# A change to a kernel

A Trainium2 kernel in raw Bass. Each change is traced through the code before it is run; then its result is given, and at the end why.

## The inputs

From the reference program:

~~~python
D_MODEL = 1024
BATCH = 1
SEQ = 1024
DEPTH = 1
DEC_BATCH = 8
DEC_SEQ = 1
PAST_LEN = 256
PAGE_SIZE = 128
SSM_INNER = 2 * D_MODEL
SSM_HEAD_DIM = 64
SSM_HEADS = SSM_INNER // SSM_HEAD_DIM
SSM_GROUPS = 4
SSM_STATE = 128
SSM_CONV = 4
SSM_CHUNK = 128
SSM_GN = SSM_GROUPS * SSM_STATE
SSM_CONV_DIM = SSM_INNER + 2 * SSM_GN
ATTN_HEAD_DIM = 64
ATTN_HEADS = D_MODEL // ATTN_HEAD_DIM
ATTN_KV_HEADS = 4
ATTN_WIDTH = ATTN_HEADS * ATTN_HEAD_DIM
IDX_HEADS = 4
IDX_DIM = 64
IDX_WEIGHT_SCALE = IDX_HEADS ** -0.5 * IDX_DIM ** -0.5
TOPK_MAX = 256
Q_BLOCK = 128
ROPE_THETA = 10000.0
FFN_HIDDEN = ((8 * D_MODEL + 3 * 256 - 1) // (3 * 256)) * 256
NORM_EPS = 1e-6
IN_SPLITS = (SSM_INNER, SSM_INNER, SSM_GN, SSM_GN, SSM_HEADS,
             ATTN_WIDTH, ATTN_KV_HEADS * ATTN_HEAD_DIM, ATTN_KV_HEADS * ATTN_HEAD_DIM,
             IDX_HEADS * IDX_DIM, IDX_DIM, IDX_HEADS, D_MODEL, D_MODEL)
IN_DIM = sum(IN_SPLITS)
kernel_name = 'ssd_dsa_gated_hybrid_step'
~~~

The reference program's inputs, by name, type and shape:

~~~text
x_prompt: float32 [1, 1024, 1024]
x_sample: float32 [8, 1, 1024]
cache_k: float32 [1, 20, 128, 4, 64]
cache_v: float32 [1, 20, 128, 4, 64]
cache_kidx: float32 [1, 20, 128, 64]
state_conv: float32 [1, 8, 3, 3072]
state_ssm: float32 [1, 8, 32, 64, 128]
page_table: int32 [8, 2]
c_prompt: float32 [1, 1024]
c_sample: float32 [8, 1024]
w_ada: float32 [1, 1024, 6144]
b_ada: float32 [1, 6144]
norm1_g: float32 [1, 1024]
w_in: float32 [1, 1024, 9060]
conv_w: float32 [1, 4, 3072]
conv_b: float32 [1, 3072]
dt_bias: float32 [1, 32]
a_log: float32 [1, 32]
d_skip: float32 [1, 32]
ssm_norm_g: float32 [1, 2048]
w_proj_ssm: float32 [1, 2048, 1024]
w_proj_attn: float32 [1, 1024, 1024]
w_out: float32 [1, 1024, 1024]
norm2_g: float32 [1, 1024]
w_ffn_in: float32 [1, 1024, 5632]
w_ffn_out: float32 [1, 2816, 1024]
final_g: float32 [1024]
~~~

## The kernel

This version passes the check below. Parts that the changes do not touch are left out, as marked.

~~~python
from contextlib import ExitStack
import concourse.bass as bass
from concourse import mybir
F32 = mybir.dt.float32
F32R = mybir.dt.float32r
I32 = mybir.dt.int32
BF16 = mybir.dt.bfloat16
ALU = mybir.AluOpType
ACT = mybir.ActivationFunctionType
AX = mybir.AxisListType
P = 128
D = 1024
SEQ, DEC = 1024, 8
NT = SEQ + DEC
TT = SEQ // P
KB = D // P
TC, CW = 3, NT // 3
EPS = 1e-6
INNER, HEADS, HD, GROUPS, NST, CONV = 2048, 32, 64, 4, 128, 4
GW = INNER // GROUPS
GH = HEADS // GROUPS
XBC = INNER + 2 * GROUPS * NST
AH, KVH = 16, 4
IH = 4
# ... lines 25 to 34 left out
ATT_SCALE = HD ** -0.5
# ... lines 36 to 38 left out
RING = 3
# ... lines 40 to 44 left out
    slabs, span = [], {}
# ... lines 46 to 72 left out
def ring_landed(K, n):
    return K.landed[n % RING], 16 * sum(len(K.slabs[m]) for m in range(n % RING, n + 1, RING))
# ... lines 75 to 78 left out
        for place, src in K.slabs[n]:
            eng.dma_start(place(K.ring[:, n % RING, :]), src).then_inc(K.landed[n % RING], 16)
def slab_of(K, n, k=KB):
    return K.ring[:, n % RING, :].rearrange("p (k n) -> p k n", k=k)
def modulation(K):
    nc, A, ps = K.nc, K.A, K.ps
# ... lines 85 to 196 left out
    nc, ps = K.nc, K.ps
# ... lines 198 to 203 left out
        stat = sb("stat", [P, 4, 9])
# ... lines 205 to 279 left out
    nc, A, ps = K.nc, K.A, K.ps
# ... lines 281 to 289 left out
        gemm, out_of_ps = K.sem("qkv_in_psum"), K.sem("qkv_rows")
# ... lines 291 to 310 left out
        units = [(s, src, w, dst, h) for s in range(n_slabs) for src, w, dst in turns(s) for h in range(2)]
# ... lines 312 to 438 left out
    nc, A, ps = K.nc, K.A, K.ps
# ... lines 440 to 447 left out
        gemm, sig_done, sig_out = K.sem("gate_sums"), K.sem("gate_sigmoids"), [K.store_sem(f"gate_out{i}") for i in range(2)]
# ... lines 449 to 452 left out
        units = [(i, h) for i in range(2, TT) for h in range(IH)]
# ... lines 454 to 553 left out
def attend(K, T):
    nc, ps = K.nc, K.ps
    with ExitStack() as ctx:
# ... lines 557 to 598 left out
            def turn(n):
                i = tile(n)
                pe.wait_ge(probs, n + 1)
                for q in range(turn_groups(n), turn_groups(n) + (1 if i < 4 else 2)):
                    e = seen["prob", q]
                    bank_free(pe, e)
                    b0 = 4 * (q - turn_groups(n))
                    for b in range(b0, min(b0 + 4, i + 1)):
                        mm = nc.tensor.transpose(ps[:, 4 + e % 2, P * (b - b0):P * (b - b0) + P],
                                                 prob[:, n % 2, P * b:P * b + P], K.ident[:])
                    mm.then_inc(t_ps, 1)
# ... lines 610 to 671 left out
        def _(act):
            e = 0
            def move(upto):
                nonlocal e
                while e < upto:
# ... lines 677 to 685 left out
                    else:
                        act.wait_ge(y_ps, q + 1)
                        half = q % 2
# ... lines 689 to 691 left out
            def exp(n):
# ... lines 693 to 696 left out
                nc.scalar.activation(prob[:, n % 2, 0:L], prob[:, n % 2, 0:L], ACT.Exp, bias=nbias[:, n % 2:n % 2 + 1],
                                     scale=ATT_SCALE, accum_out=total[:, n % 2:n % 2 + 1]).then_inc(probs, 1)
# ... lines 699 to 703 left out
def attend_samples(K, T):
    nc, A, ps = K.nc, K.A, K.ps
    KP = 2
    with ExitStack() as ctx:
# ... lines 708 to 723 left out
        stat = sb("sstat", [P, 4])
# ... lines 725 to 735 left out
        def _(sp):
# ... lines 737 to 740 left out
            for cache, dst, done in (("cache_kidx", ipage, i_in), ("cache_k", kpage, k_in), ("cache_v", vpage, v_in)):
                n_pool = A[cache].shape[1]
                for b in range(DEC):
                    for j in range(NPAGE):
                        at = sp.value_load(pages[0:1, NPAGE * b + j:NPAGE * b + j + 1], min_val=0, max_val=n_pool - 1)
                        src = A[cache][0, bass.ds(at, 1)]
                        src = src.rearrange("a t d -> (a t) d" if cache == "cache_kidx" else "a t g d -> (a t) (g d)")
# ... lines 748 to 752 left out
        def _(pe):
            tr, mm = nc.tensor.transpose, nc.tensor.matmul
# ... lines 755 to 816 left out
        def _(act):
# ... lines 818 to 831 left out
            nc.scalar.activation(sp_[:], sp_[:], ACT.Exp, bias=stat[:, 1:2], scale=ATT_SCALE,
                                 accum_out=stat[:, 2:3]).then_inc(exp_done, 1)
        @block.vector
        def _(dve):
# ... lines 836 to 842 left out
            for p in range(KP):
                src = T.q_s[:, 512 * p:512 * p + 512].rearrange("b (g r d) -> b r g d", g=2, r=gq)
# ... lines 845 to 889 left out
            for p in range(KP):
                for g in range(2):
                    for odd in range(2):
                        kv = 2 * p + g
                        src = ps[HD * g:HD * g + HD, 6 + p, 0:P].rearrange("p (b k a o) -> p k a o b", k=KVH, a=2, o=2)
                        c = v.tensor_copy(T.qT[HD * odd:HD * odd + HD, 2 * kv:2 * kv + 2, SEQ:NT], src[:, kv, :, odd, :])
            c.then_inc(y_done, 1)
def steps(K, S):
    nc, A, ps = K.nc, K.A, K.ps
    NC = TT * HEADS
    W = NC + DEC
    with ExitStack() as ctx:
# ... lines 902 to 906 left out
        spread = sb("spread", [HEADS, 17])
# ... lines 908 to 917 left out
        def _(act):
            nc.scalar.activation(a_row[:], K.heads_row[:, 1, :], ACT.Exp).then_inc(a_done, 1)
            nc.scalar.activation(a_col[:], K.heads_col[:, 1:2], ACT.Exp).then_inc(a_done, 1)
            act.wait_ge(arg_ready, 1)
            nc.scalar.activation(e[:], e[:], ACT.Exp).then_inc(exp_done, 1)
            act.wait_ge(sdec_arg, 1)
            nc.scalar.activation(spread[:, 0:DEC], spread[:, 0:DEC], ACT.Exp).then_inc(sdec, 1)
            act.wait_ge(sums, 1)
            for bank, dst in ((0, S.e_acs[:].rearrange("p c h -> p (c h)")), (1, d_end[:]),
                              (2, S.c_dec[:].rearrange("p c h -> p (c h)"))):
                nc.scalar.activation(dst, ps[:, bank, 0:NC], ACT.Exp).then_inc(decays, 1)
        @block.tensor
        def _(pe):
            pe.wait_ge(dta_done, 1)
            dta = S.dta[:].rearrange("p c h -> p (c h)")
            nc.tensor.matmul(ps[:, 0, 0:NC], K.le[:], dta, start=True, stop=True)
            nc.tensor.matmul(ps[:, 1, 0:NC], K.gt[:], dta, start=True, stop=True)
            nc.tensor.matmul(ps[:, 2, 0:NC], K.ones[:], dta, start=True, stop=True).then_inc(sums, 1)
# ... lines 936 to 942 left out
        def _(dve):
# ... lines 944 to 969 left out
            v.tensor_tensor(S.dta[:], dt3, a_row[:].unsqueeze(1).to_broadcast([P, TT, HEADS]), ALU.mult).then_inc(dta_done, 1)
# ... lines 971 to 973 left out
            v.tensor_scalar(spread[:, 0:DEC], u[0:HEADS, NC:W], a_col[:], None, ALU.mult).then_inc(sdec_arg, 1)
# ... lines 975 to 980 left out
            link(v.tensor_copy(S.hx[:].rearrange("p b s -> p (b s)"), ps[:, 3, 0:17 * 16]))
def ssm(K, hT, S):
    nc, A, ps = K.nc, K.A, K.ps
    first = K.span["g0"][0]
    FBS = 6
    PW = CONV - 1 + NT
    with ExitStack() as ctx:
# ... lines 988 to 990 left out
        posts = sb("post", [P, 2, FBS, SEQ])
        z = sb("z", [P, TT, GW])
        tail = sb("tail", [P, FBS, 11])
        tail_rows = sb("tail_rows", [11, FBS, P])
        st_rows = sb("st_rows", [DEC * 3, FBS, P])
        wg = sb("wg", [P, 5, FBS])
        cx, ct = sb("cx", [P, FBS, DEC]), sb("ct", [P, FBS, DEC])
        zs, xdt_s = sb("zs", [P, 4, DEC]), sb("xdt_s", [P, 4, DEC])
        bc_diag = sb("bc_diag", [P, 2, 4, P])
        stt = sb("stt", [P, 4, 4, NST])
# ... lines 1001 to 1005 left out
        seg = sb("seg", [P, GH, P])
        m = sb("m", [P, 2, GH, P])
        xt, xdt, xw, xd = sb("xt", [P, GW]), sb("xdt", [P, 2, GW]), sb("xw", [P, 2, GW]), sb("xd", [P, 2, GW])
        y, ysq2 = sb("ssm_y", [P, 2, GW]), sb("ssm_ysq", [P, GW])
        state = sb("state", [P, GW])
        yT = sb("ssm_yT", [P, 2, 4, P])
        stat = sb("ssm_stat", [P, 4, 2])
        fin = sb("fin", [P, 4, P])
        gemm, pre_done, conv_done, post_done = K.sem("xbc_sums"), K.sem("pre_done"), K.sem("conv_done"), K.sem("post_done")
        conv_step, tails = K.sem("conv_step"), K.sem("tails_kept")
        z_ps, z_done, zs_ps, zs_done = K.sem("z_sums"), K.sem("z_done"), K.sem("zs_sums"), K.sem("zs_done")
        st_in, st_used = K.store_sem("conv_state_in"), K.sem("conv_state_turned")
        rows_ps, rows_done, rows_out = K.sem("tail_rows_in_psum"), K.sem("tail_rows_done"), K.store_sem("tail_rows_stored")
        cs_sum, cs_done = K.sem("sample_conv_sum"), K.sem("sample_conv_done")
        diag, bc_ps, bc_used = K.sem("bc_diag_done"), K.sem("bc_in_psum"), K.sem("bc_used")
        s_in, s_dec, s_new, s_out = K.store_sem("states_in"), K.sem("states_decayed"), K.sem("states_new"), K.store_sem("states_stored")
        sstep, ysq_done, yss_ps, yroot, yrooted = (K.sem(n) for n in (
            "sample_ssm_step", "ysq_done", "ysq_summed", "yroot_arg", "yroot_done"))
        seg_in, seg_ps, m_exp, m_done = K.sem("seg_in"), K.sem("seg_in_psum"), K.sem("m_exp"), K.sem("m_done")
        bcb_ps, cb_done, xt_ps, xt_done = K.sem("cb_b_in_psum"), K.sem("cb_b_done"), K.sem("xt_in_psum"), K.sem("xt_done")
        xdt_done, xw_done, xd_done = K.sem("xdt_done"), K.sem("xw_done"), K.sem("xd_done")
        yd_ps, yo_ps, sp_ps = K.sem("ydiag_in_psum"), K.sem("yoff_in_psum"), K.sem("state_in_psum")
        yo_done, s_scaled, s_done, yd_done = K.sem("yoff_done"), K.sem("state_decayed"), K.sem("state_done"), K.sem("ydiag_done")
        ystep, ygated, ysquared, ymean, yroot2, ynormed = (K.sem(n) for n in (
            "y_step", "y_gated", "y_squared", "y_mean", "y_root", "y_normed"))
        yT_ps, yT_done, yT_out = K.sem("ssm_yT_in_psum"), K.sem("ssm_yT_done"), [K.store_sem(f"ssm_yT_stored{i}") for i in range(2)]
        fin_ps, fin_done, fin_out = K.sem("final_in_psum"), K.sem("final_done"), K.store_sem("final_stored")
        old_out = K.store_sem("old_conv_rows_stored")
        block = ctx.enter_context(nc.Block())
        here = [3, 3, 2, 2, 2, 2, 2, 2]
        before = [sum(here[:c]) for c in range(TT + 1)]
        blocks_at = [[f for f in range(FBS) if before[c] < 3 * f + 3 <= before[c + 1]] for c in range(TT)]
        def feature(g, f):
# ... lines 1039 to 1082 stand in the diff
                    for k in range(2):
                        v.tensor_tensor(bc_diag[:, k], K.ident[:].unsqueeze(1).to_broadcast([P, 4, P]),
                                        cx[:, 4 + k, 4 * q:4 * q + 4].unsqueeze(2).to_broadcast([P, 4, P]), ALU.mult)\
                            .then_inc(diag, 1)
                    pool.wait_ge(s_in, 16 * 4 * (h + 1))
                    for b in range(4):
                        d = v.tensor_tensor(stt[:, b], stt[:, b],
# ... lines 1090 to 1114 stand in the diff
                        pool.wait_ge(yd_done, 2 * (n - 1))
                    xh = xt[:].rearrange("p (h d) -> p h d", d=HD)
                    def per_head(vec):
                        return vec.unsqueeze(2).to_broadcast([P, GH, HD])
                    v.tensor_tensor(xw[:, c % 2].rearrange("p (h d) -> p h d", d=HD), xh,
# ... lines 1120 to 1125 stand in the diff
                store(g, TT - 1)
# ... lines 1127 to 1138 stand in the diff
            def unit(g, j):
                f, c, u = j // TC, j % TC, FBS * TC * g + j
                if j % (2 * TC) == 0:
                    pe.wait_ge(*ring_landed(K, slab(g, f // 2)))
                if u >= 2:
                    pe.wait_ge(pre_done, u - 1)
                w = slab_of(K, slab(g, f // 2))
                for k in range(KB):
                    a = mm(ps[:, 6 + u % 2, 0:CW], w[:, k, P * (f % 2):P * (f % 2) + P],
                           hT[:, k, CW * c:CW * c + CW], start=(k == 0), stop=(k == KB - 1))
                a.then_inc(gemm, 1)
            def front(g, c):
                n = TT * g + c
                post = posts[:, g % 2]
                cols = slice(P * c, P * c + P)
                if c == 0:
# ... lines 1155 to 1160 stand in the diff
                tr(ps[:, 0, P:2 * P], post[:, 4, cols], K.ident[:])
                mm(ps[:, 0, 0:P], post[:, 4, cols], post[:, 5, cols], start=True, stop=True).then_inc(bcb_ps, 1)
                if n:
                    pe.wait_ge(xt_done, n)
                    pe.wait_ge(xdt_done, n)
                for j in range(4):
                    t = tr(ps[:, 3, P * j:P * j + P], post[:, j, cols], K.ident[:])
                t.then_inc(xt_ps, 1)
                pe.wait_ge(seg_in, n + 1)
                if n:
                    pe.wait_ge(m_exp, n)
                for half in range(2):
                    s = mm(ps[:, 1 + half, :], K.gt[:], seg[:, 4 * half:4 * half + 4, :].rearrange("p h l -> p (h l)"),
                           start=True, stop=True)
                s.then_inc(seg_ps, 1)
            def back(g, c):
                n = TT * g + c
                post = posts[:, g % 2]
                cols = slice(P * c, P * c + P)
                pe.wait_ge(m_done, n + 1)
                pe.wait_ge(xdt_done, n + 1)
                if n:
                    pe.wait_ge(yd_done, 2 * n)
                for r in range(GH):
                    d = mm(ps[:, 5, HD * r:HD * r + HD], m[:, c % 2, r, :], xdt[:, c % 2, HD * r:HD * r + HD],
                           start=True, stop=True)
                d.then_inc(yd_ps, 1)
                if c:
                    pe.wait_ge(s_done, n)
                    if n > 1:
                        pe.wait_ge(yo_done, n - g - 1)
                    mm(ps[:, 4, :], post[:, 5, cols], state[:], start=True, stop=True).then_inc(yo_ps, 1)
                pe.wait_ge(xw_done, n + 1)
                pe.wait_ge(cb_done, 2 * n + 2)
                ahead = n + 2 if c + 1 < TT else n + 1
                pe.wait_ge(xt_done, ahead)
                pe.wait_ge(xdt_done, ahead)
                if c == TT - 1:
                    pe.wait_ge(s_done, n)
                mm(ps[:, 3, :], btok[:, c % 2, :], xw[:, c % 2, :], start=True, stop=True).then_inc(sp_ps, 1)
            def turn(g, c):
                n = TT * g + c
                pe.wait_ge(ynormed, n + 1)
                pe.wait_ge(cb_done, 2 * min(n + 3, TT * (g + 1)))
                if c == TT - 1:
                    pe.wait_ge(yT_done, n)
# ... lines 1207 to 1261 stand in the diff
                a.then_inc(yss_ps, 1)
                pe.wait_ge(z_done, 16 * (g + 1))
                pe.wait_ge(zs_done, g + 1)
                pe.wait_ge(bc_used, 2 * (g + 1))
                pe.wait_ge(yroot, g + 1)
                front(g, 0)
                for c in range(TT):
                    if c + 1 < TT:
                        front(g, c + 1)
                    if g + 1 < GROUPS:
# ... lines 1272 to 1286 stand in the diff
            def silu(g, f):
                act.wait_ge(conv_done, FBS * g + f + 1)
                a.activation(posts[:, g % 2, f, :], posts[:, g % 2, f, :], ACT.Silu).then_inc(post_done, 1)
            def keep(g, j):
                f, c, u = j // TC, j % TC, FBS * TC * g + j
                act.wait_ge(gemm, u + 1)
                if c == 0 and FBS * g + f >= 2:
                    act.wait_ge(conv_done, FBS * g + f - 1)
                    act.wait_ge(tails, FBS * g + f - 1)
                a.copy(pre[:, f % 2, CONV - 1 + CW * c:CONV - 1 + CW * c + CW], ps[:, 6 + u % 2, 0:CW]).then_inc(pre_done, 1)
            for f in range(FBS):
                for c in range(TC):
                    keep(0, TC * f + c)
# ... lines 1300 to 1377 stand in the diff
            nconv, nss, ny = [0], [0], [0]
            def link(ins, sem, count):
                count[0] += 1
                ins.then_inc(sem, 1)
                dve.wait_ge(sem, count[0])
            nconv[0] = 1
            def convolve(g, f):
                b, post, src = feature(g, f), posts[:, g % 2, f, :], pre[:, f % 2, :]
                dve.wait_ge(pre_done, 18 * g + 3 * f + 3)
                if g == 0 and f == 0:
                    dve.wait_ge(conv_step, 1)
                if g and f == 0:
                    dve.wait_ge(rows_ps, g)
                v.tensor_copy(tail[:, f, :], src[:, SEQ:PW]).then_inc(tails, 1)
                link(v.tensor_scalar(post, src[:, 0:SEQ], K.vecs[:, b:b + 1], K.vecs[:, 96 + b:97 + b], ALU.mult, ALU.add),
                     conv_step, nconv)
                for i in range(1, CONV):
                    ins = v.scalar_tensor_tensor(post, src[:, i:i + SEQ], K.vecs[:, 24 * i + b:24 * i + b + 1], post,
                                                 ALU.mult, ALU.add)
                    if i < CONV - 1:
# ... lines 1398 to 1400 left out
            for f in range(FBS):
                convolve(0, f)
            for g in range(GROUPS):
                allv = K.vecs[:, 0:120].rearrange("p (i b) -> p i b", b=24)
# ... lines 1405 to 1407 left out
                dve.wait_ge(st_used, g + 1)
                dve.wait_ge(tails, FBS * (g + 1))
                if g:
                    dve.wait_ge(cs_done, g)
                def tap(i):
                    return wg[:, i, :].unsqueeze(2).to_broadcast([P, FBS, DEC])
                old = ps[:, 5, 0:24 * FBS].rearrange("p (f b j) -> p f b j", f=FBS, j=3)
                link(v.tensor_tensor(ct[:], tail[:, :, 3:11], tap(3), ALU.mult), sstep, nss)
                link(v.tensor_tensor(ct[:], ct[:], tap(4), ALU.add), sstep, nss)
                for i in range(3):
                    w8 = tmp[:, 0, 0, 0:FBS * DEC].rearrange("p (f b) -> p f b", f=FBS)
                    link(v.tensor_tensor(w8, old[:, :, :, i], tap(i), ALU.mult), sstep, nss)
                    ins = v.tensor_tensor(ct[:], ct[:], w8, ALU.add)
                    if i < 2:
                        link(ins, sstep, nss)
                    else:
                        ins.then_inc(cs_sum, 1)
                dve.wait_ge(cs_done, g + 1)
                hx = S.hx[:, 4 * g:4 * g + 4, :]
                link(v.tensor_tensor(xdt_s[:], cx[:, 0:4, :], hx[:, :, 8:16], ALU.mult), sstep, nss)
                for q in range(2):
                    h = 2 * g + q
                    dve.wait_ge(bc_ps, 2 * h + 2)
                    dve.wait_ge(s_dec, h + 1)
                    for b in range(0, 4, 2):
                        for i in (b, b + 1):
                            bb = ps[:, 6, P * i:P * i + P].unsqueeze(1).to_broadcast([P, 4, NST])
                            t = v.tensor_tensor(tmp[:, i % 2], bb,
                                                xdt_s[:, :, 4 * q + i].unsqueeze(2).to_broadcast([P, 4, NST]), ALU.mult)
# ... lines 1437 to 1440 left out
                    t.then_inc(s_new, 1)
                    dve.wait_ge(s_new, h + 1)
                    for b in range(0, 4, 2):
# ... lines 1444 to 1448 left out
                        else:
                            t.then_inc(bc_used, 1)
                            dve.wait_ge(bc_used, h + 1)
# ... lines 1452 to 1465 left out
                def heads(vec):
                    return vec.unsqueeze(2).to_broadcast([P, GH, HD])
                def front(c):
# ... lines 1469 to 1472 left out
                    v.tensor_tensor(cbm[:, c % 2, :], ps[:, 0, 0:P], K.le[:], ALU.mult).then_inc(cb_done, 1)
                    v.tensor_copy(btok[:, c % 2, :], ps[:, 0, P:2 * P]).then_inc(cb_done, 1)
                    dve.wait_ge(xt_ps, n + 1)
                    dve.wait_ge(xt_done, n + 1)
                    if n >= 2:
                        dve.wait_ge(yd_ps, n - 1)
                    v.tensor_tensor(xdt[:, c % 2, :].rearrange("p (h d) -> p h d", d=HD),
                                    ps[:, 3, :].rearrange("p (h d) -> p h d", d=HD),
                                    heads(S.dt[:, c, GH * g:GH * g + GH]), ALU.mult).then_inc(xdt_done, 1)
                    dve.wait_ge(m_exp, n + 1)
                    dve.wait_ge(cb_done, 2 * n + 2)
                    v.tensor_tensor(m[:, c % 2], m[:, c % 2], cbm[:, c % 2, :].unsqueeze(1).to_broadcast([P, GH, P]),
                                    ALU.mult).then_inc(m_done, 1)
                def back(c):
# ... lines 1487 to 1489 left out
                    dve.wait_ge(yd_ps, n + 1)
                    dve.wait_ge(xd_done, n + 1)
                    if n >= 2:
                        dve.wait_ge(yT_ps, n - 1)
                    v.tensor_tensor(yc, ps[:, 5, :], xd[:, c % 2, :], ALU.add).then_inc(yd_done, 2)
# ... lines 1495 to 1519 left out
                def scale(c):
# ... lines 1521 to 1534 left out
def second_slabs(A):
    slabs, span = [], {}
# ... lines 1537 to 1560 left out
        self.slabs, self.span = second_slabs(K.A)
# ... lines 1562 to 1564 left out
        self.landed = [kept("raw_slab_landed0"), kept("raw_slab_landed1")]
# ... lines 1566 to 1572 left out
        for at, src in parts:
# ... lines 1574 to 1602 left out
        mm = nc.tensor.matmul(out, al, bh, start=False, stop=(i == len(terms) - 1))
    return mm
def merge(K, W, merged):
    nc, A, ps = K.nc, K.A, K.ps
# ... lines 1607 to 1609 left out
    with ExitStack() as ctx:
# ... lines 1611 to 1618 left out
        gemm, freed, done = K.sem("m_sums"), K.sem("m_bank_free"), K.sem("m_done")
# ... lines 1620 to 1632 left out
        def _(act):
            def load(q):
# ... lines 1635 to 1638 left out
                src = A["s_ssm"][KB * s:KB * s + KB] if s < 2 else A["s_att"]
# ... lines 1640 to 1710 left out
def project_out(K, W, merged, source):
    nc, A, ps = K.nc, K.A, K.ps
    first = W.span["out"][0]
    with ExitStack() as ctx:
# ... lines 1715 to 1720 left out
        x_in, gate_in, gemm = K.sem("o_x_in"), K.sem("o_gate_in"), K.sem("o_sums")
# ... lines 1722 to 1781 left out
    nc, A, ps = K.nc, K.A, K.ps
    shift, scale = K.modT[:, 2, :, :], K.modT[:, 3, :, :]
# ... lines 1784 to 1789 left out
        stat = sb("stat", [P, 4, 9])
# ... lines 1791 to 1879 left out
    nc, A, ps = K.nc, K.A, K.ps
# ... lines 1881 to 1886 left out
        silu, prod = sb("f_silu", [P, 2, CW]), sb("f_prod", [P, 2, CW])
# ... lines 1888 to 1890 left out
        stat = sb("f_stat", [P, 4, 9])
# ... lines 1892 to 2006 left out
def program(nc, A):
    K = Chip()
    K.nc, K.A = nc, A
    K.slabs, K.span = weight_slabs(A)
    A["s_sig"] = nc.dram_tensor("s_sig", (2 * KB, P, NT), F32, kind="Internal").ap()
    A["s_att"] = nc.dram_tensor("s_att", (KB, P, NT), F32, kind="Internal").ap()
    A["s_ssm"] = nc.dram_tensor("s_ssm", (2 * KB, P, SEQ), F32, kind="Internal").ap()
    A["s_x1"] = nc.dram_tensor("s_x1", (NT, D), F32, kind="Internal").ap()
    A["s_gates"] = nc.dram_tensor("s_gates", (4, P, D), F32, kind="Internal").ap()
    with ExitStack() as ctx:
        def sb(name, shape, into=None):
            return (into or ctx).enter_context(nc.sbuf_tensor(name, shape, F32))
        K.lent = []
# ... lines 2020 to 2032 left out
        K.sem = lend
# ... lines 2034 to 2037 left out
        K.store_sem = stores.__getitem__
        K.ps = ctx.enter_context(nc.psum_tensor("ps", [P, 8, 512], F32))
        K.landed = [kept(f"slab_landed{i}") for i in range(RING)]
        K.ident_in, K.const_in = kept("ident_in"), kept("const_in")
        K.ident = sb("ident", [P, P])
        K.vecs = sb("vecs", [P, 152])
        K.modT = sb("modT", [P, 4, KB, 9])
        K.ysT = sb("ysT", [P, INNER // P, DEC])
# ... lines 2046 to 2048 left out
        with ExitStack() as first:
            K.ring = sb("ring", [P, RING, SLAB], first)
            K.le, K.gt, K.ones, K.diag_off = (sb(n, [P, P], first) for n in ("le", "gt", "ones", "diag_off"))
# ... lines 2052 to 2054 left out
            hT = sb("hT", [P, KB, NT], first)
            norm_stage(K, "n1", 0, hT, x_tile)
            with ExitStack() as att:
                T = Chip()
# ... lines 2059 to 2065 left out
                with ExitStack() as keys:
                    T.kT, T.kiT = sb("kT", [P, KVH, SEQ], keys), sb("kiT", [P, SEQ], keys)
                    T.qiT = sb("qiT", [P, 2, SEQ], keys)
                    T.bias = keys.enter_context(nc.sbuf_tensor("sel_bias", [P, BIAS_AT[TT]], BF16))
# ... lines 2070 to 2105 left out
    half = HD // 2
# ... lines 2107 to 2129 left out
    arrays, A = {}, {}
# ... lines 2131 to 2134 left out
        A[name] = nc.dram_tensor(f"in_{name}", a.shape, _mybir.dt.from_np(a.dtype), kind="ExternalInput").ap()
    for name, shape in _OUTS:
        A[name] = nc.dram_tensor(f"out_{name}", shape, F32, kind="ExternalOutput").ap()
# ... lines 2138 to 2140 left out
~~~

## The check

Each version is built for the chip and then run in the instruction-level simulator with its race detector on. The run must end, and the outputs must be finite and agree with the reference within bounds. A version can fail by a data race, a semaphore race, a deadlock, NaN or inf, wrong values, a read of memory that it has not written, or a refusal by the build. The simulator fills memory that was never written with NaN and refuses most reads of bytes that still belong to an earlier tile. The race detector takes semaphore waits and drains, with what follows from them, as order. Queue order serves between TensorE's matmuls and transposes, except in the row-tile case below; on another engine it does not order a compute instruction's write after an earlier compute instruction's read, whatever the distance. It also counts as data races, when nothing orders them, two engines on one PSUM bank and 32-partition quadrant, reads included; two matmuls from different row tiles of one tiling mode into one bank and quadrant; and two Pool instructions in which different Q7 cores both read or both write the same 16 partitions, the cores being counted from each operand's start partition. A wait on an engine's compute instruction covers its earlier compute instructions. Most reads of SBUF or PSUM bytes last written under another tensor's name are refused, padding included.

## Change 1, to the kernel above

~~~diff
--- before.py
+++ after.py
@@ -1039,44 +1039,75 @@
             return 4 * g + f if f < 4 else (16 + g if f == 4 else 20 + g)
         def slab(g, i):
             return first + 5 * g + i
+        def states(g, q, name):
+            heads = A[name][0, 4 * q:4 * q + 4, GH * g:GH * g + GH]
+            return heads.rearrange("b h p n -> b (h p) n").rearrange("b (k q) n -> q b k n", q=P)
         @block.sync
         def _(sp):
+            def load_slab(g, i):
+                n = slab(g, i) + RING
+                if n < len(K.slabs):
+                    sp.wait_ge(*((gemm, 18 * g + 6 * (i + 1)) if i < 3 else (zs_ps, 2 * g + i - 2)))
+                    for place, src in K.slabs[n]:
+                        sp.dma_start(place(K.ring[:, n % RING, :]), src).then_inc(K.landed[n % RING], 16)
+            def load_conv_rows(g):
+                for f in range(FBS):
+                    c = P * feature(g, f)
+                    sp.dma_start(st_rows[:, f, :], A["state_conv"][0, :, :, c:c + P].rearrange("b j c -> (b j) c"))\
+                        .then_inc(st_in, 16)
+            def load_states(h):
+                for b in range(4):
+                    sp.dma_start(stt[:, b], states(h // 2, h % 2, "state_ssm")[:, b]).then_inc(s_in, 16)
+            def exchange_states(h):
+                sp.wait_ge(s_new, h + 1)
+                for b in range(4):
+                    sp.dma_start(states(h // 2, h % 2, "ssm_sample")[:, b], stt[:, b]).then_inc(s_out, 16)
+                if h + 1 < 2 * GROUPS:
+                    sp.wait_ge(s_out, 16 * 4 * (h + 1))
+                    sp.wait_ge(bc_used, h + 1)
+                    load_states(h + 1)
+            sp.dma_start(A["conv_sample"][0, :, 0:2, :], A["state_conv"][0, :, 1:3, :]).then_inc(old_out, 16)
+            load_conv_rows(0)
+            load_states(0)
+            for i in range(3):
+                load_slab(0, i)
             for g in range(GROUPS):
-                for i in range(5):
-                    n = slab(g, i) + RING
-                    if n < len(K.slabs):
-                        if i < 3:
-                            sp.wait_ge(gemm, 18 * g + 6 * (i + 1))
-                        else:
-                            sp.wait_ge(zs_ps, 2 * g + i - 2)
-                        for place, src in K.slabs[n]:
-                            sp.dma_start(place(K.ring[:, n % RING, :]), src).then_inc(K.landed[n % RING], 16)
+                sp.wait_ge(rows_done, 2 * (g + 1))
+                for f in range(FBS):
+                    c = P * feature(g, f)
+                    sp.dma_start(A["conv_prompt"][0, 0, :, c:c + P], tail_rows[0:3, f, :]).then_inc(rows_out, 16)
+                    sp.dma_start(A["conv_sample"][0, :, 2, c:c + P], tail_rows[3:11, f, :]).then_inc(rows_out, 16)
+                if g + 1 < GROUPS:
+                    sp.wait_ge(st_used, g + 1)
+                    load_conv_rows(g + 1)
+                load_slab(g, 3)
+                exchange_states(2 * g)
+                load_slab(g, 4)
+                exchange_states(2 * g + 1)
+                if g + 1 < GROUPS:
+                    for i in range(3):
+                        load_slab(g + 1, i)
+            sp.wait_ge(s_out, 16 * 8 * GROUPS)
+            sp.wait_ge(rows_out, 16 * 2 * FBS * GROUPS)
+            sp.wait_ge(old_out, 16)
         @block.gpsimd
         def _(pool):
             v = nc.gpsimd
             v.memset(pre[:, :, 0:CONV - 1], 0.0).then_inc(conv_step, 1)
-            pool.dma_start(A["conv_sample"][0, :, 0:2, :], A["state_conv"][0, :, 1:3, :]).then_inc(old_out, 16)
-            def rows_in(g):
-                for f in range(FBS):
-                    c = P * feature(g, f)
-                    pool.dma_start(st_rows[:, f, :], A["state_conv"][0, :, :, c:c + P].rearrange("b j c -> (b j) c"))\
-                        .then_inc(st_in, 16)
-            def states(g, q, name):
-                heads = A[name][0, 4 * q:4 * q + 4, GH * g:GH * g + GH]
-                return heads.rearrange("b h p n -> b (h p) n").rearrange("b (k q) n -> q b k n", q=P)
             def store(g, c):
                 pool.wait_ge(yT_done, TT * g + c + 1)
                 pool.dma_start(A["s_ssm"].rearrange("k p n -> p k n")[:, 4 * g:4 * g + 4, P * c:P * c + P],
                                yT[:, c % 2]).then_inc(yT_out[c % 2], 16)
-            rows_in(0)
+            def segments(g, c):
+                n = TT * g + c
+                if n:
+                    pool.wait_ge(seg_ps, n)
+                v.tensor_tensor(seg[:], K.le[:].unsqueeze(1).to_broadcast([P, GH, P]),
+                                S.dta[:, c, GH * g:GH * g + GH].unsqueeze(2).to_broadcast([P, GH, P]), ALU.mult)\
+                    .then_inc(seg_in, 1)
             for g in range(GROUPS):
                 for q in range(2):
                     h = 2 * g + q
-                    if h:
-                        pool.wait_ge(s_out, 16 * 4 * h)
-                        pool.wait_ge(bc_used, h)
-                    for b in range(4):
-                        pool.dma_start(stt[:, b], states(g, q, "state_ssm")[:, b]).then_inc(s_in, 16)
                     pool.wait_ge(cs_done, g + 1)
                     if h:
                         pool.wait_ge(bc_ps, 2 * h)
@@ -1090,25 +1121,9 @@
                                             S.hx[:, 4 * g:4 * g + 4, 4 * q + b].unsqueeze(2).to_broadcast([P, 4, NST]),
                                             ALU.mult)
                     d.then_inc(s_dec, 1)
-                    if q == 0:
-                        pool.wait_ge(rows_done, 2 * (g + 1))
-                        for f in range(FBS):
-                            c = P * feature(g, f)
-                            pool.dma_start(A["conv_prompt"][0, 0, :, c:c + P], tail_rows[0:3, f, :]).then_inc(rows_out, 16)
-                            pool.dma_start(A["conv_sample"][0, :, 2, c:c + P], tail_rows[3:11, f, :]).then_inc(rows_out, 16)
-                        if g + 1 < GROUPS:
-                            pool.wait_ge(st_used, g + 1)
-                            rows_in(g + 1)
-                    pool.wait_ge(s_new, h + 1)
-                    for b in range(4):
-                        pool.dma_start(states(g, q, "ssm_sample")[:, b], stt[:, b]).then_inc(s_out, 16)
+                segments(g, 0)
                 for c in range(TT):
                     n = TT * g + c
-                    if n:
-                        pool.wait_ge(seg_ps, n)
-                    v.tensor_tensor(seg[:], K.le[:].unsqueeze(1).to_broadcast([P, GH, P]),
-                                    S.dta[:, c, GH * g:GH * g + GH].unsqueeze(2).to_broadcast([P, GH, P]), ALU.mult)\
-                        .then_inc(seg_in, 1)
                     pool.wait_ge(xt_done, n + 1)
                     if n >= 2:
                         pool.wait_ge(sp_ps, n - 1)
@@ -1120,6 +1135,8 @@
                                     per_head(S.ddt[:, c, GH * g:GH * g + GH]), ALU.mult).then_inc(xw_done, 1)
                     v.tensor_tensor(xd[:, c % 2].rearrange("p (h d) -> p h d", d=HD), xh,
                                     per_head(K.heads_row[:, 2, GH * g:GH * g + GH]), ALU.mult).then_inc(xd_done, 1)
+                    if c + 1 < TT:
+                        segments(g, c + 1)
                     if c >= 2:
                         store(g, c - 2)
                 store(g, TT - 2)
@@ -1127,12 +1144,9 @@
                 pool.wait_ge(fin_done, g + 1)
                 pool.dma_start(A["ssm_prompt"][0, 0].rearrange("h p n -> (h p) n")[GW * g:GW * g + GW]
                                .rearrange("(k q) n -> q k n", q=P), fin[:]).then_inc(fin_out, 16)
-            pool.wait_ge(s_out, 16 * 8 * GROUPS)
-            pool.wait_ge(rows_out, 16 * 2 * FBS * GROUPS)
             for i in range(2):
                 pool.wait_ge(yT_out[i], 8 * TT * GROUPS)
             pool.wait_ge(fin_out, 16 * GROUPS)
-            pool.wait_ge(old_out, 16)
         @block.tensor
         def _(pe):
             tr, mm = nc.tensor.transpose, nc.tensor.matmul
@@ -1155,6 +1169,9 @@
                     pe.wait_ge(post_done, FBS * (g + 1))
                 if n:
                     pe.wait_ge(cb_done, 2 * n)
+                if g and c == 0:
+                    pe.wait_ge(yT_done, n)
+                    pe.wait_ge(s_done, n)
                 if c >= 2:
                     pe.wait_ge(yT_done, n - 2)
                     pe.wait_ge(s_done, n - 1)
@@ -1207,55 +1224,67 @@
                 for j in range(4):
                     t = tr(ps[:, 0, P * j:P * j + P], y[:, c % 2, P * j:P * j + P], K.ident[:])
                 t.then_inc(yT_ps, 1)
+            def z_unit(g, u):
+                i, t, w = u // TT, u % TT, slab_of(K, slab(g, 3 + u // TT))
+                if t == 0:
+                    pe.wait_ge(*ring_landed(K, slab(g, 3 + i)))
+                if u + g >= 2:
+                    pe.wait_ge(z_done, 2 * TT * g + u - 1)
+                if g and u == 0:
+                    pe.wait_ge(m_exp, TT * g)
+                for k in range(KB):
+                    a = mm(ps[:, 1 + u % 2, 0:256], hT[:, k, P * t:P * t + P], w[:, k, :], start=(k == 0), stop=(k == KB - 1))
+                a.then_inc(z_ps, 1)
+            def z_samples(g, i):
+                w = slab_of(K, slab(g, 3 + i))
+                if g:
+                    pe.wait_ge(fin_done, g)
+                for fb in range(2):
+                    for k in range(KB):
+                        a = mm(ps[:, 4, DEC * (2 * i + fb):DEC * (2 * i + fb) + DEC], w[:, k, P * fb:P * fb + P],
+                               hT[:, k, SEQ:NT], start=(k == 0), stop=(k == KB - 1))
+                a.then_inc(zs_ps, 1)
+            def raw_rows(g):
+                pe.wait_ge(st_in, 16 * FBS * (g + 1))
+                if g:
+                    pe.wait_ge(yd_done, 2 * TT * g)
+                for f in range(FBS):
+                    t = tr(ps[:, 5, 24 * f:24 * f + 24], st_rows[:, f, :], K.ident[0:24, 0:24])
+                t.then_inc(st_used, 1)
+                pe.wait_ge(pre_done, 18 * (g + 1))
+                pe.wait_ge(tails, FBS * (g + 1))
+                for f in range(FBS):
+                    t = tr(ps[0:11, 6 + f // 3, P * (f % 3):P * (f % 3) + P], tail[:, f, :], K.ident[:])
+                t.then_inc(rows_ps, 1)
+            def spread(g, q):
+                h = 2 * g + q
+                pe.wait_ge(diag, 2 * h + 2)
+                if q == 0:
+                    pe.wait_ge(rows_done, 2 * (g + 1))
+                else:
+                    pe.wait_ge(bc_used, h)
+                for k in range(2):
+                    mm(ps[:, 6 + k, :], K.ones[:], bc_diag[:, k].rearrange("p b n -> p (b n)"),
+                       start=True, stop=True).then_inc(bc_ps, 1)
+            def final_state(g):
+                pe.wait_ge(s_done, TT * (g + 1))
+                for j in range(4):
+                    t = tr(ps[:, 4, P * j:P * j + P], state[:, P * j:P * j + P], K.ident[:])
+                t.then_inc(fin_ps, 1)
             for j in range(FBS * TC):
                 unit(0, j)
             for g in range(GROUPS):
-                if g:
-                    pe.wait_ge(yT_done, TT * g)
-                    pe.wait_ge(s_done, TT * g)
-                    pe.wait_ge(fin_done, g)
-                for i in range(2):
-                    n = slab(g, 3 + i)
-                    pe.wait_ge(*ring_landed(K, n))
-                    w = slab_of(K, n)
-                    for t in range(TT):
-                        u = 16 * g + 8 * i + t
-                        if u >= 4:
-                            pe.wait_ge(z_done, u - 3)
-                        if g and i == 0 and t < 4:
-                            pe.wait_ge(m_exp, TT * g)
-                            pe.wait_ge(cb_done, 2 * TT * g)
-                            pe.wait_ge(xdt_done, TT * g)
-                        for k in range(KB):
-                            a = mm(ps[:, u % 4, 0:256], hT[:, k, P * t:P * t + P], w[:, k, :],
-                                   start=(k == 0), stop=(k == KB - 1))
-                        a.then_inc(z_ps, 1)
-                    if i == 0:
-                        pe.wait_ge(pre_done, 18 * (g + 1))
-                    for fb in range(2):
-                        for k in range(KB):
-                            a = mm(ps[:, 4, DEC * (2 * i + fb):DEC * (2 * i + fb) + DEC], w[:, k, P * fb:P * fb + P],
-                                   hT[:, k, SEQ:NT], start=(k == 0), stop=(k == KB - 1))
-                    a.then_inc(zs_ps, 1)
-                    if i == 0:
-                        pe.wait_ge(st_in, 16 * FBS * (g + 1))
-                        for f in range(FBS):
-                            t = tr(ps[:, 5, 24 * f:24 * f + 24], st_rows[:, f, :], K.ident[0:24, 0:24])
-                        t.then_inc(st_used, 1)
-                        pe.wait_ge(tails, FBS * (g + 1))
-                        for f in range(FBS):
-                            t = tr(ps[0:11, 6 + f // 3, P * (f % 3):P * (f % 3) + P], tail[:, f, :], K.ident[:])
-                        t.then_inc(rows_ps, 1)
-                for q in range(2):
-                    h = 2 * g + q
-                    pe.wait_ge(diag, 2 * h + 2)
-                    if q == 0:
-                        pe.wait_ge(rows_done, 2 * (g + 1))
-                    else:
-                        pe.wait_ge(bc_used, h)
-                    for k in range(2):
-                        mm(ps[:, 6 + k, :], K.ones[:], bc_diag[:, k].rearrange("p b n -> p (b n)"),
-                           start=True, stop=True).then_inc(bc_ps, 1)
+                for u in range(2 * TT):
+                    z_unit(g, u)
+                    if u == 0 and g:
+                        turn(g - 1, TT - 1)
+                        final_state(g - 1)
+                    if u == 1:
+                        raw_rows(g)
+                    if u in (4, 12):
+                        spread(g, u // TT)
+                    if u % TT == TT - 1:
+                        z_samples(g, u // TT)
                 pe.wait_ge(ysq_done, g + 1)
                 for j in range(4):
                     a = mm(ps[:, 5, 0:DEC], K.ones[:], ysq[:, j, :], start=(j == 0), stop=(j == 3))
@@ -1272,15 +1301,12 @@
                         for j in range(before[c], before[c + 1] - 1):
                             unit(g + 1, j)
                     back(g, c)
+                    if c:
+                        turn(g, c - 1)
                     if g + 1 < GROUPS:
                         unit(g + 1, before[c + 1] - 1)
-                    if c:
-                        turn(g, c - 1)
-                turn(g, TT - 1)
-                pe.wait_ge(s_done, TT * (g + 1))
-                for j in range(4):
-                    t = tr(ps[:, 4, P * j:P * j + P], state[:, P * j:P * j + P], K.ident[:])
-                t.then_inc(fin_ps, 1)
+            turn(GROUPS - 1, TT - 1)
+            final_state(GROUPS - 1)
         @block.scalar
         def _(act):
             a = nc.scalar
@@ -1300,78 +1326,83 @@
                 if f:
                     silu(0, f - 1)
             silu(0, FBS - 1)
+            def decay(g, c):
+                n = TT * g + c
+                act.wait_ge(xt_ps, n + 1)
+                if n:
+                    act.wait_ge(xd_done, n)
+                a.copy(xt[:], ps[:, 3, :]).then_inc(xt_done, 1)
+                act.wait_ge(seg_ps, n + 1)
+                if n >= 2:
+                    act.wait_ge(yd_ps, n - 1)
+                a.activation(m[:, c % 2].rearrange("p h l -> p (h l)"), ps[:, 1:3, :].rearrange("p a n -> p (a n)"),
+                             ACT.Exp).then_inc(m_exp, 1)
+            def norm(g, c):
+                n = TT * g + c
+                act.wait_ge(ygated, n + 1)
+                if n:
+                    act.wait_ge(ysquared, n)
+                a.activation(ysq2[:], y[:, c % 2, :], ACT.Square, accum_out=stat[:, 0, c % 2:c % 2 + 1])\
+                    .then_inc(ysquared, 1)
+                act.wait_ge(ymean, n + 1)
+                a.activation(stat[:, 2, c % 2:c % 2 + 1], stat[:, 1, c % 2:c % 2 + 1], ACT.Sqrt).then_inc(yroot2, 1)
+            def out(g, c):
+                n = TT * g + c
+                act.wait_ge(yT_ps, n + 1)
+                if n >= 2:
+                    act.wait_ge(yT_out[c % 2], 16 * (n // 2))
+                for j in range(4):
+                    k = 136 + 4 * g + j
+                    o = a.activation(yT[:, c % 2, j, :], ps[:, 0, P * j:P * j + P], ACT.Copy, scale=K.vecs[:, k:k + 1])
+                o.then_inc(yT_done, 1)
+            def keep_final(g):
+                act.wait_ge(fin_ps, g + 1)
+                if g:
+                    act.wait_ge(fin_out, 16 * g)
+                a.copy(fin[:].rearrange("p k n -> p (k n)"), ps[:, 4, :]).then_inc(fin_done, 1)
             for g in range(GROUPS):
-                def z_rows(i):
-                    for t in range(TT):
-                        u = 16 * g + 8 * i + t
-                        act.wait_ge(z_ps, u + 1)
-                        if g and i == 0 and t == 0:
-                            act.wait_ge(ygated, TT * g)
-                        a.activation(z[:, t, 256 * i:256 * i + 256], ps[:, u % 4, 0:256], ACT.Silu).then_inc(z_done, 1)
-                z_rows(0)
-                act.wait_ge(rows_ps, g + 1)
-                if g:
-                    act.wait_ge(rows_out, 16 * 2 * FBS * g)
-                for half in range(2):
-                    a.copy(tail_rows[:, 3 * half:3 * half + 3, :].rearrange("p f c -> p (f c)"),
-                           ps[0:11, 6 + half, 0:3 * P]).then_inc(rows_done, 1)
-                act.wait_ge(cs_sum, g + 1)
-                a.activation(cx[:], ct[:], ACT.Silu).then_inc(cs_done, 1)
-                z_rows(1)
+                for u in range(2 * TT):
+                    i, t = u // TT, u % TT
+                    act.wait_ge(z_ps, 2 * TT * g + u + 1)
+                    if g and u == 0:
+                        act.wait_ge(ygated, TT * g)
+                    a.activation(z[:, t, 256 * i:256 * i + 256], ps[:, 1 + u % 2, 0:256], ACT.Silu).then_inc(z_done, 1)
+                    if u == 0 and g:
+                        out(g - 1, TT - 1)
+                        keep_final(g - 1)
+                    if u == 1:
+                        act.wait_ge(rows_ps, g + 1)
+                        if g:
+                            act.wait_ge(rows_out, 16 * 2 * FBS * g)
+                        for half in range(2):
+                            a.copy(tail_rows[:, 3 * half:3 * half + 3, :].rearrange("p f c -> p (f c)"),
+                                   ps[0:11, 6 + half, 0:3 * P]).then_inc(rows_done, 1)
+                        act.wait_ge(cs_sum, g + 1)
+                        a.activation(cx[:], ct[:], ACT.Silu).then_inc(cs_done, 1)
                 act.wait_ge(zs_ps, 2 * g + 2)
                 a.activation(zs[:].rearrange("p b s -> p (b s)"), ps[:, 4, 0:4 * DEC], ACT.Silu).then_inc(zs_done, 1)
                 act.wait_ge(yroot, g + 1)
                 a.activation(yrs[:], yrs[:], ACT.Sqrt).then_inc(yrooted, 1)
-                def decay(c):
-                    n = TT * g + c
-                    act.wait_ge(xt_ps, n + 1)
-                    if n:
-                        act.wait_ge(xd_done, n)
-                    a.copy(xt[:], ps[:, 3, :]).then_inc(xt_done, 1)
-                    act.wait_ge(seg_ps, n + 1)
-                    if n >= 2:
-                        act.wait_ge(yd_ps, n - 1)
-                    a.activation(m[:, c % 2].rearrange("p h l -> p (h l)"), ps[:, 1:3, :].rearrange("p a n -> p (a n)"),
-                                 ACT.Exp).then_inc(m_exp, 1)
-                def norm(c):
-                    n = TT * g + c
-                    act.wait_ge(ygated, n + 1)
-                    if n:
-                        act.wait_ge(ysquared, n)
-                    a.activation(ysq2[:], y[:, c % 2, :], ACT.Square, accum_out=stat[:, 0, c % 2:c % 2 + 1])\
-                        .then_inc(ysquared, 1)
-                    act.wait_ge(ymean, n + 1)
-                    a.activation(stat[:, 2, c % 2:c % 2 + 1], stat[:, 1, c % 2:c % 2 + 1], ACT.Sqrt).then_inc(yroot2, 1)
-                def out(c):
-                    n = TT * g + c
-                    act.wait_ge(yT_ps, n + 1)
-                    if n >= 2:
-                        act.wait_ge(yT_out[c % 2], 16 * (n // 2))
-                    for j in range(4):
-                        k = 136 + 4 * g + j
-                        o = a.activation(yT[:, c % 2, j, :], ps[:, 0, P * j:P * j + P], ACT.Copy, scale=K.vecs[:, k:k + 1])
-                    o.then_inc(yT_done, 1)
-                decay(0)
+                decay(g, 0)
                 for c in range(TT):
                     if c + 1 < TT:
-                        decay(c + 1)
-                    if g + 1 < GROUPS:
-                        if c:
-                            for f in blocks_at[c - 1]:
-                                silu(g + 1, f)
-                        for j in range(before[c], before[c + 1]):
-                            keep(g + 1, j)
+                        decay(g, c + 1)
+                    units = list(range(before[c], before[c + 1])) if g + 1 < GROUPS else []
+                    if units and c:
+                        for f in blocks_at[c - 1]:
+                            silu(g + 1, f)
+                    for j in units[:-1]:
+                        keep(g + 1, j)
                     if c:
-                        out(c - 1)
-                    norm(c)
-                out(TT - 1)
+                        out(g, c - 1)
+                    for j in units[-1:]:
+                        keep(g + 1, j)
+                    norm(g, c)
                 if g + 1 < GROUPS:
                     for f in blocks_at[TT - 1]:
                         silu(g + 1, f)
-                act.wait_ge(fin_ps, g + 1)
-                if g:
-                    act.wait_ge(fin_out, 16 * g)
-                a.copy(fin[:].rearrange("p k n -> p (k n)"), ps[:, 4, :]).then_inc(fin_done, 1)
+            out(GROUPS - 1, TT - 1)
+            keep_final(GROUPS - 1)
         @block.vector
         def _(dve):
             v = nc.vector
~~~

### Trace

1. The hunks in order, without judgement.
- Sync: gains `states`, `load_slab`, `load_conv_rows`, `load_states` and `exchange_states`. It takes over `st_rows`, `stt`, `tail_rows` and the `old_out` DMAs (semaphores `st_in`, `s_in`, `s_out`, `rows_out`, `old_out`).
- Pool: loses those DMAs and the `s_new` wait. `segments(g, c+1)` moves behind `xw` and `xd` of chunk c.
- PE `front`: waits for `yT_done` and `s_done` at c = 0.
- PE z phase: banks 1 and 2 instead of 0 to 3. `raw_rows` runs after u = 1, `spread` after u = 4 and 12, `z_samples` after u = 7 and 15. The last `turn` and `final_state` of a group run after u = 0 of the next.
- PE loop: `turn(g, c-1)` comes before the last unit of the chunk.
- ACT: the matching order. `out` comes before the last `keep`, and the late `out` and `keep_final` follow z unit 0.

2. Sync ring loads. `load_slab(g,i)` fills slab 5g+i+3. Slab(0,3) comes from `load_slab(0,0)` at `gemm` 6, slab(0,4) at 12, slab(1,0) at 18. Slabs (1,1) and (1,2) wait for `zs_ps` 1 and 2, signalled after u = 7 and u = 15, after every read of those slots. Slab(1,3) waits for `gemm` 24, which the units inside group 0's chunk loop reach. Could an exchange ahead of `load_slab(0,4)` starve PE? Slab(0,4) needed at u = 8 is already requested by `load_slab(0,1)`. Slab(1,2), loaded by `load_slab(0,4)`, is needed only in the chunk loop. This closes.

3. State exchange on sync. For h = 0: `s_in` 64, Pool `s_dec` 1, DVE `s_new` 1, four stores, `s_out` 64, `bc_used` 1, then loads for h = 1. DVE's y pass reads `stt` until `bc_used`, and Pool's writes are covered through `s_dec` and `s_new`. PE's `spread(0,1)` waits for `diag` 4, which Pool signals before it waits for `s_in` 128. Is there a cycle? The load for h = 1 needs `bc_used` 1, which needs only `spread(0,0)` after u = 4. No cycle. The last wait is 16·8·4 = 512 against 8·64 = 512. The full-total waits never have a later batch in flight on the same semaphore.

4. Conv rows. `raw_rows(0)` needs `st_in` 96, `pre_done` 18 and `tails` 6. All come from work issued earlier. Sync waits for `rows_done` 2, stores, then waits for `st_used` 1 before refilling `st_rows`. ACT waits for `rows_out` 192g before overwriting `tail_rows`; 12 stores of 16 give 192 per group. The moved DMAs are plain same-type copies, legal on sync. DRAM source and destination regions are unchanged.

5. z banks. Unit 2 of group 0 waits for `z_done` 1, the reader of bank 1. At g = 1, u = 0 the test `u + g >= 2` is false. Does anything guard bank 1? `pe.wait_ge(m_exp, TT * g)` waits for m_exp 8. That ACT instruction follows all 16 z reads of group 0 and itself reads banks 1 and 2. At u = 1 the wait is `z_done` 16. At g = 3, u = 15 it is 48+14 = 62, exactly unit 13's reader. Before seg matmuls, `z_done` 16(g+1) stands. ACT rewrites `z` only after `ygated` 8g.

6. Delayed tail of a group. At g = 1 after u = 0, `turn(0,7)` waits for `ynormed` 8, `cb_done` 16 and `yT_done` 7, then writes bank 0. `norm(0,7)` is before ACT's z loop, so `ynormed` can arrive. ACT handles z 0, then `out(0,7)` and `keep_final(0)`, the same order as PE. `front(1,0)` overwrites bank 0 only after `yT_done` 8, and bank 3 only after `s_done` 8, `xt_done` 8 and `xdt_done` 8.

7. `final_state(0)` puts transposes in bank 4 after the `ynormed` wait of `turn`. Normalising follows the gated sum, so the yoff result of bank 4 is consumed. `z_samples(1,0)` waits for `fin_done` 1. Its successors wait through `zs_done` before `back(1,1)` writes bank 4. Could DVE overwrite `state` during the transposes? Its group 1 update needs `sp_ps` 9, from `back(1,0)`, after the transposes. The exact wait is in lines left out. `y[:,1]` is protected by the printed `dve.wait_ge(yT_ps, n - 1)`: at n = 9 it asks for 8, the late turn.

8. Banks 5, 6 and 7. `raw_rows(g)` waits for `yd_done` 16g, so bank 5's previous reader is done. `pre_done` 18(g+1) frees 6 and 7. `spread(g,0)` waits for `rows_done`, `spread(g,1)` for `bc_used` 2g+1, and the next units come after `bc_used` 2(g+1). The `ysq` sum in bank 5 waits for `ysq_done`, a DVE result after its reads of `old`.

9. z phase cycle. ACT stops at `cs_sum` after u = 1. DVE needs `st_used` and `tails`; PE has issued `raw_rows` by then. PE may run u = 2 and 3, then wait for `z_done` 3 until `cs_done`. Pool's diag needs `cs_done` and gives PE `diag` 2 at u = 4. It closes. Pool at group 1 first waits for `yT_done` 8 and `fin_done` 1; PE and ACT deliver both around u = 0, long before `spread(1,0)`.

10. Pool segments. `segments(g,c+1)` waits for `seg_ps` n+1, so `seg` is no longer read. It now stands behind `xd(c)`, which may need `yd_done` 2(n-1), that is DVE `back(c-2)`. PE has issued `back(c-2)` before `front(c+1)`. `xw(c)` needs `sp_ps` n-1, also from `back(c-2)`, and `xt_done` n+1 from `decay(c)`. At c = 3: `front(4)` needs seg 4, which needs `back(1)`; PE runs `back(1)` and `back(2)` first. No cycle on PE. At a group start, `segments(1,0)` waits for `seg_ps` 8, met.

11. Reordered unit and turn. At c = 1, PE now waits for `ynormed` 1 in `turn(0,0)` before unit(1,4). ACT does keep 3, `out(0,0)`, keep 4, `norm(0,1)`. PE and ACT agree. `pre_done` for the last unit u needs keep u-2, already issued. Could DVE wait for keep 4 before `scale(0)`? If `convolve` for block 1 (`blocks_at[1]`) preceded `scale(c-1)`, the cycle would be keep, `out`, `turn`, `ynormed`. DVE's chunk loop lies in lines 1521 to 1534, left out. The printed lines show no such order and it cannot be decided here.

12. Bank 0 at c = 7: `turn(6)` overwrites what `out(5)` read. Its `ynormed` wait rests on `norm(6)`, which ACT runs after `out(5)`; the new ACT order keeps `norm(g, c)` last. `front(c+1)` data is released by `cb_done` of n+3. Late silus after `norm(7)` need only `conv_done`, whose pre rows were all kept.

13. Weighing. Every new bank reuse and every moved DMA has a closing wait. The riskiest new access is the late `turn(g-1, 7)` in bank 0 against `front(g, 0)`, closed by `pe.wait_ge(yT_done, n)`. The remaining doubt is a deadlock through the unseen DVE order of step 11. The forecast is a pass.

Verdict before the run: it passes the check (chance of passing: 80 in 100).

### Result

The version passed the check.

## Why change 1 passed

A near version failed with a data race:

~~~text
RaceCondition: Single-core race (core 0)
READ(ring) without proper synchronization with prior op WRITE(ring) that updates slab_landed1 to 240, but this READ only waited on slab_landed1 >= 224. The prior op is SDMA packets on HWDGE queue of SP (qSPDynamicHW) engines 0,1,2,3,4,5,6,7,8,9,10,11,12,13,14,15 (#143 on engine 0).
Prior Instruction I-9820 :  SP DMACopy wait:S[xbc_sums]>=6 out=[dt.float32@ring_set+2048:[[6144, 128], [256, 8], [1, 256]]] in=[dt.float32@in_w_in_set:[[9060, 128], [1159680, 8], [1, 256]]] queue=qSPDynamicHW mode=Copy oob_is_err=True cce_op=AluOpType.bypass single_packet=False ant_dge_precooked=True  update:S[slab_landed1]+=16
[cut]
~~~

From that version to this one:

~~~diff
--- before.py
+++ after.py
@@ -1225,6 +1225,4 @@
                     t = tr(ps[:, 0, P * j:P * j + P], y[:, c % 2, P * j:P * j + P], K.ident[:])
                 t.then_inc(yT_ps, 1)
-            for j in range(FBS * TC):
-                unit(0, j)
             def z_unit(g, u):
                 i, t, w = u // TT, u % TT, slab_of(K, slab(g, 3 + u // TT))
~~~

The weight ring could most easily have broken. It has three slots, and sync refills slot `n % RING` on a count of finished gemm units (for `i >= 3`, of finished `z_samples` sums), through `sp.wait_ge(*((gemm, 18 * g + 6 * (i + 1)) if i < 3 else (zs_ps, 2 * g + i - 2)))`. The gemm count marks the last read only if each unit is issued once. Slab(0,0) serves units j = 0 to 5, so gemm 6 means that it has been read. The single loop `for j in range(FBS * TC):` with `unit(0, j)`, kept before the group loop, makes 18 increments.

The near version had this loop a second time, ahead of `def z_unit`, and so made 36. The first pass brought `xbc_sums` to 6, and sync issued the refill (I-9820, wait `xbc_sums` >= 6), which raises `slab_landed1` to 240. The second pass read the slab again behind `ring_landed`, a wait for only 224, already met. The message cuts off the reading instruction; it is likely a matmul of the second pass. The rule, that a read needs proper synchronization with the write before it, comes from the message. The loop also stands once in the kernel before the change, where the same once-only count protected the ring.

On a chip. No chip run of this version is shown, and a pass in the simulator leaves that open.

The trace in hindsight. The forecast was right. Step 2 decided the ring, but it took gemm 6 as the end of the reads and never counted the calls of `unit`. Step 11 is false twice: "before unit(1,4)" should be unit(1,5), since `before[1]` = 3 and `before[2]` = 6 give units 3, 4 and 5; and "keep 3, `out(0,0)`, keep 4" should be keep 3, keep 4, `out(0,0)`, keep 5. Its DVE question therefore concerns keep 5. Step 3 is false in "needs only `spread(0,0)`": `bc_used` 1 also needs `s_dec` 1 from Pool, behind `s_in` 64. Steps 7 and 11 rested on left-out DVE lines; the run settles in the simulator that no deadlock follows and that `state` is not raced.

To carry over. When helpers are moved around a producer loop, check that the loop still runs exactly once, because a slot refill keyed to a unit count such as gemm 6 is safe only if that count marks the last read.
